# A change to a kernel

A Trainium2 kernel in Tile. Each change is traced through the code before it is run; then its result is given, and at the end why.

## The inputs

From the reference program:

~~~python
D_MODEL = 1024
BATCH = 1
SEQ = 1024
DEPTH = 2
N_MIXERS = 2
N_META = 16
EXPAND = 2
E_POOL = EXPAND * D_MODEL
POOL_WINDOWS = (2, 4, 8, 16)
N_POOL_GROUPS = len(POOL_WINDOWS)
POOL_GROUP_DIM = E_POOL // N_POOL_GROUPS
E_HGRN = EXPAND * D_MODEL
HGRN_HEAD_DIM = 128
N_HGRN_HEADS = E_HGRN // HGRN_HEAD_DIM
CHUNK = 64
PAD_FRONT = (-N_META) % CHUNK
N_POOL_LAYERS = (DEPTH + 1) // 2
N_HGRN_LAYERS = DEPTH // 2
EPS = 1e-6
kernel_name = "hybrid_pool_hgrn2_meta"
_drawn_inputs = setup_inputs
def setup_inputs(seed: int = 0) -> dict:
    key = jax.random.key(seed)
    ks = jax.random.split(key, 12)
    nrm = jax.random.normal
    f32 = jnp.float32
    return {
        "x": nrm(ks[0], (BATCH, SEQ, D_MODEL), f32),
        "meta_tokens": nrm(ks[1], (N_META, D_MODEL), f32),
        "norm_w": 1.0 + 0.05 * nrm(ks[2], (DEPTH, D_MODEL), f32),
        "pool_w_in": nrm(ks[3], (N_POOL_LAYERS, D_MODEL, 2 * E_POOL), f32) * D_MODEL ** -0.5,
        "pool_w_grp": nrm(ks[4], (N_POOL_LAYERS, N_POOL_GROUPS, POOL_GROUP_DIM, POOL_GROUP_DIM), f32) * POOL_GROUP_DIM ** -0.5,
        "pool_scale": 1.0 + 0.1 * nrm(ks[5], (N_POOL_LAYERS, E_POOL), f32),
        "pool_w_out": nrm(ks[6], (N_POOL_LAYERS, E_POOL, D_MODEL), f32) * E_POOL ** -0.5,
        "hgrn_w_in": nrm(ks[7], (N_HGRN_LAYERS, D_MODEL, 4 * E_HGRN), f32) * D_MODEL ** -0.5,
        "hgrn_lb_logits": 1.0 + 0.5 * nrm(ks[8], (DEPTH, E_HGRN), f32),
        "hgrn_o_norm": 1.0 + 0.05 * nrm(ks[9], (N_HGRN_LAYERS, E_HGRN), f32),
        "hgrn_w_out": nrm(ks[10], (N_HGRN_LAYERS, E_HGRN, D_MODEL), f32) * E_HGRN ** -0.5,
        "final_norm_w": 1.0 + 0.05 * nrm(ks[11], (D_MODEL,), f32),
    }
def setup_inputs(seed=0):
    import zlib
    import numpy as np
    out = dict(_drawn_inputs(seed))
    spreads = {}
    factors = {}
    for name, (base, spread) in spreads.items():
        noise = np.random.default_rng([zlib.crc32(name.encode()), seed]).standard_normal(out[name].shape)
        drawn = base * np.exp(spread * noise) if base else spread * noise
        out[name] = __import__('jax').numpy.asarray(drawn.astype(out[name].dtype))
    for name, factor in factors.items():
        out[name] = (out[name] * factor).astype(out[name].dtype)
    return out
~~~

## The kernel

This version passes the check below. Parts that the changes do not touch are left out, as marked.

~~~python
from contextlib import ExitStack
import concourse.bass as bass
import concourse.tile as tile
from concourse import mybir
from concourse.masks import make_identity
from concourse._compat import with_exitstack
F32 = mybir.dt.float32
F32R = mybir.dt.float32r
U8 = mybir.dt.uint8
AF = mybir.ActivationFunctionType
ALU = mybir.AluOpType
P = 128
D = 1024
KD = D // P
META = 16
SEQ = 1024
L = META + SEQ
NT = SEQ // P
E = 2048
ME = E // P
WINDOWS = (2, 4, 8, 16)
HEADS = 16
EPS = 1e-6
CH = 260
PT = 2 * CH
TP = (
# ... lines 27 to 29 left out
TT = [(0, META)] + [(META + i * P, P) for i in range(NT)]
PRODUCTS = ("P1", "P2", "P6", "P5", "P7", "P3", "P4")
OPENS = ("P1", "P2", "P5")
BANK_A = ("P1", "P6", "P7", "P4")
PIECES = {
# ... lines 35 to 37 left out
LOOK = 3
LB_MIN = -3.4
# ... lines 40 to 56 left out
):
    nc = tc.nc
    vec, act, pool, pe = nc.vector, nc.scalar, nc.gpsimd, nc.tensor
    mul, add, sub = ALU.mult, ALU.add, ALU.subtract
    cst = ctx.enter_context(tc.tile_pool(name="cst", bufs=1))
    wp = ctx.enter_context(tc.tile_pool(name="wp", bufs=1))
    un = ctx.enter_context(tc.tile_pool(name="un", bufs=1))
    ps_mm = ctx.enter_context(tc.tile_pool(name="ps_mm", bufs=3, space=bass.MemoryType.PSUM))
    ps_at = ctx.enter_context(tc.tile_pool(name="ps_at", bufs=2, space=bass.MemoryType.PSUM))
    dr = ctx.enter_context(tc.tile_pool(name="dr", bufs=1, space=bass.MemoryType.DRAM))
    x = x.rearrange("b l d -> (b l) d")
    outf = out.rearrange("b l d -> (b l) d")
    h_dram = dr.tile([SEQ, D], F32, tag="h", name="h_dram")
    u_dram = dr.tile([ME, P, L], F32, tag="u", name="u_dram")
    s_dram = dr.tile([ME, P, L], F32, tag="s", name="s_dram")
    g_dram = dr.tile([HEADS, P, L], F32, tag="g", name="g_dram")
    a_dram = dr.tile([HEADS, P, SEQ], F32, tag="a", name="a_dram")
    def unit(name, dtype=F32, n=L):
        return un.tile([P, n], dtype, tag="u", name=name, bufs=36)
    def half(name):
        return un.tile([P, 2, CH], F32, tag="h", name=name, bufs=8)
    def load_tokens(p, i, ht=None):
        t0, tn = TP[p][i]
        ht = unit("ht") if ht is None else ht
        nc.sync.dma_start(ht[:tn, :D], meta_tokens if t0 == 0 else x[t0 - META : t0 - META + tn])
        return ht
    def mmbanks():
        return ps_mm.tile([P, 2, 512], F32, tag="mm", name="mm")
    def atbank():
        return ps_at.tile([P, 512], F32, tag="at", name="at")
    ident = cst.tile([P, P], F32, tag="ident", name="ident")
    make_identity(nc, ident)
    nhalf = cst.tile([P, 16], F32, tag="nhalf", name="nhalf")
    pool.memset(nhalf, -0.5)
    invc = cst.tile([P, 16], F32, tag="invc", name="invc")
    for i in range(15):
        pool.memset(invc[:, i : i + 1], 1.0 / (i + 1))
    m32 = cst.tile([P, 512], U8, tag="m32", name="m32")
    def rstd_into(r, ssq, tn, n, dim):
        vec.tensor_scalar(r[:tn, :n], ssq[:tn, :n], 1.0 / dim, EPS, mul, add)
        pool.tensor_tensor(r[:tn, :n], r[:tn, :n], nhalf[:tn, :n], ALU.pow)
    def small(name, bufs=4):
        return cst.tile([P, 16], F32, tag=name, name=name, bufs=bufs)
    def rawtile():
        return wp.tile([P, 1024], F32, tag="raw", name="raw", bufs=3)
    keep = [cst.tile([P, L], F32, tag=f"keep{i}", name=f"keep{i}") for i in range(2)]
    rows0 = []
    vr = [rawtile()[:48, :P], rawtile()[:32, :P]]
    nc.sync.dma_start(vr[0][0:32], hgrn_lb_logits.rearrange("a (k p) -> (a k) p", p=P))
    nc.sync.dma_start(vr[0][32:48], norm_w.rearrange("a (k p) -> (a k) p", p=P))
    nc.sync.dma_start(vr[1][0:16], pool_scale.rearrange("a (k p) -> (a k) p", p=P))
    nc.sync.dma_start(vr[1][16:32], hgrn_o_norm.rearrange("a (k p) -> (a k) p", p=P))
    for i in (1, 2):
        rows0.append(load_tokens(0, i, keep[i - 1]))
    vecs = cst.tile([P, 80], F32, tag="vecs", name="vecs")
    nw = [vecs[:, 32:40], vecs[:, 40:48]]
    pscale = vecs[:, 48:64]
    onorm = vecs[:, 64:80]
    for v, o in ((vr[0], 0), (vr[1], 48)):
        n = v.shape[0]
        b = atbank()
        pe.transpose(out=b[:, :n], in_=v, identity=ident[:n, :n])
        vec.tensor_copy(vecs[:, o : o + n], b[:, :n])
    lbd = cst.tile([P, 16], F32, tag="lbd", name="lbd")
    vec.tensor_tensor(lbd, vecs[:, 16:32], vecs[:, 0:16], sub)
    lm = small("lm", 1)
    vec.tensor_reduce(lm[:, 0:1], lbd, op=ALU.min, axis=mybir.AxisListType.X)
    fps = atbank()
    pe.transpose(out=fps[:1, :P], in_=lm[:, 0:1], identity=ident)
    vec.tensor_reduce(lm[0:1, 1:2], fps[:1, :P], op=ALU.min, axis=mybir.AxisListType.X)
    vec.tensor_scalar(lm[0:1, 2:3], lm[0:1, 1:2], LB_MIN, None, ALU.is_ge)
    flag = cst.tile([1, 1], mybir.dt.int32, tag="flag", name="flag")
    vec.tensor_copy(flag, lm[0:1, 2:3])
    lb = cst.tile([P, 16], F32, tag="lb", name="lb")
    oml = cst.tile([P, 16], F32, tag="oml", name="oml")
    act.activation(lb, lbd, AF.Sigmoid)
    vec.tensor_scalar(oml, lb, -1.0, 1.0, mul, add)
    def split(hi, lo, src):
        act.copy(hi, src)
        vec.tensor_tensor(lo, src, hi.bitcast(F32), sub)
    def by4(ap):
        return ap.rearrange("p (s c t) -> p s c t", s=2, c=2)
    def whole(fast):
        now, due = [0], {}
        def later(k, fn):
            due.setdefault(now[0] + k, []).append(fn)
        raw_views, raws, feed, fed = [], {}, [], []
        def rawid(view):
            raw_views.append(view)
            return len(raw_views) - 1
        def ensure(i):
            for j in range(len(raws), min(i + 1, len(raw_views))):
                raws[j] = rawtile()
                v = raw_views[j]
                nc.sync.dma_start(raws[j].rearrange("p (a b) -> p a b", b=v.shape[2]), v)
        limit, spare = [7], [2]
        def fill():
            while feed and len(fed) < LOOK and limit[0] > 0:
                fed.append(feed.pop(0)())
                limit[0] -= 1
        def need():
            if not fed:
                fed.append(feed.pop(0)())
                limit[0] -= 1
            return fed.pop(0)
        def tick():
            now[0] += 1
            for fn in due.pop(now[0] - 1, []):
                fn()
            fill()
        def wslot():
            if spare[0] > 0:
                spare[0] -= 1
                return unit("w", F32R)[:, :1024].rearrange("p (h k) -> p h k", h=2)
            return wp.tile([P, 2, 512], F32R, tag="w", name="w", bufs=5)
        def split_w(src):
            w = wslot()
            if len(src.shape) == 3:
                hi, lo = (w[:, i].rearrange("p (a b) -> p a b", b=src.shape[2]) for i in range(2))
            else:
                hi, lo = w[:, 0], w[:, 1]
            split(hi, lo, src)
            return w
        def pair(view1, view2):
            i1, i2 = rawid(view1), rawid(view2)
            st = {}
            def blocks():
                r1, r2 = raws[i1], raws[i2]
                return r1[:, :512], r1[:, 512:], r2[:, :512], r2[:, 512:]
            def p1():
                ensure(i2)
                return split_w(blocks()[0])
            def p2():
                return split_w(blocks()[1])
            def p6():
                a11, a12, a21, a22 = blocks()
                s1, s2 = (half(n).rearrange("p a b -> p (a b)")[:, :512] for n in ("S1", "S2"))
                st["s1"], st["s2"] = s1, s2
                vec.tensor_tensor(s1, a21, a22, add)
                vec.tensor_tensor(s2, s1, a11, sub)
                return split_w(s2)
            def p5():
                ensure(i2 + 1)
                return split_w(st["s1"])
            def p7():
                a11, a12, a21, a22 = blocks()
                vec.tensor_tensor(a21, a11, a21, sub)
                return split_w(a21)
            def p3():
                a11, a12, a21, a22 = blocks()
                vec.tensor_tensor(a12, a12, st["s2"], sub)
                return split_w(a12)
            def p4():
                ensure(i2 + 2)
                return split_w(blocks()[3])
            feed.extend((p1, p2, p6, p5, p7, p3, p4))
        T = {n: [None, None] for n in PRODUCTS}
        def make_T(p, hn):
            d = {}
            def put(name, srcs):
                hi, lo = (unit(f"T{s}", F32R).rearrange("p (k t) -> p k t", k=4) for s in "hl")
                for i, s in enumerate(srcs):
                    n = s.shape[1]
                    split(hi[:, i * n : (i + 1) * n], lo[:, i * n : (i + 1) * n], s)
                T[name][p] = (hi, lo)
            def B(k, c):
                return [hn[2 * k + i].rearrange("p k (c t) -> p k c t", c=2)[:, :, c] for i in range(2)]
            def diff(name, xs, ys):
                t = unit("T").rearrange("p (k t) -> p k t", k=4)
                for i in range(2):
                    vec.tensor_tensor(t[:, 2 * i : 2 * i + 2], xs[i], ys[i], sub)
                d[name] = t
            def halves(t):
                return [t[:, 0:2], t[:, 2:4]]
            def s1():
                put("P1", B(0, 0))
            def s2():
                put("P2", B(1, 0))
            def s3():
                diff("1", B(0, 1), B(0, 0))
                diff("2", B(1, 1), halves(d["1"]))
                put("P6", [d["2"]])
            def s4():
                put("P5", [d["1"]])
                diff("4", B(1, 0), halves(d["2"]))
            def s5():
                diff("3", B(1, 1), B(0, 1))
                put("P7", [d["3"]])
            def s6():
                put("P3", B(1, 1))
                put("P4", [d["4"]])
            return [s1, s2, s3, s4, s5, s6]
        def tokens(p, w, ys=None, hts=None, lag=2):
            hn, held = [], {}
            def first(i):
                t0, tn = TP[p][i]
                o = t0 - p * PT
                ht, sq = hts.pop(0) if hts else load_tokens(p, i), unit("sq")
                ssq, r = small("ssq", 3), small("rstd", 4)
                if ys is not None:
                    for h in range(2):
                        b = atbank()
                        for k in range(4):
                            kk = h * 4 + k
                            pe.transpose(
                                out=b[:tn, k * P : (k + 1) * P], in_=ys[kk // 2][:, kk % 2, o : o + tn], identity=ident
                            )
                        hh = ht[:tn, h * 512 : h * 512 + 512]
                        vec.tensor_tensor(hh, hh, b[:tn], add)
                    if t0 > 0:
                        nc.sync.dma_start(h_dram[t0 - META : t0 - META + tn], ht[:tn, :D])
                act.activation(sq[:tn, :D], ht[:tn, :D], AF.Square, accum_out=ssq[:tn, 0:1])
                rstd_into(r, ssq, tn, 1, D)
                if ys is None and p == 0:
                    dg = cst.tile([P, P], F32, tag="Vm", name="dg", bufs=2)
                    pool.tensor_scalar(dg[:tn, :tn], ident[:tn, :tn], r[:tn, 0:1], None, mul)
                    held[i] = ht, dg
                else:
                    act.activation(sq[:tn, :D], ht[:tn, :D], AF.Copy, scale=r[:tn, 0:1])
                    held[i] = sq, None
            def second(i):
                if not hn:
                    hn.extend(unit("hn").rearrange("p (k t) -> p k t", k=2) for _ in range(4))
                t0, tn = TP[p][i]
                o = t0 - p * PT
                xt, dg = held.pop(i)
                b = mmbanks().rearrange("p h (k t) -> p (h k) t", t=P)
                for k in range(KD):
                    xk = xt[:tn, k * P : (k + 1) * P]
                    if dg is None:
                        pe.transpose(out=b[:, k, :tn], in_=xk, identity=ident[:tn, :tn])
                    else:
                        pe.matmul(b[:, k, :tn], lhsT=xk, rhs=dg[:tn, :tn], start=True, stop=True)
                for j in range(4):
                    ks = slice(2 * j, 2 * j + 2)
                    if j == 0 or (j == 2 and (ys is not None or p == 1)):
                        for k in (2 * j, 2 * j + 1):
                            act.activation(hn[j][:, k % 2, o : o + tn], b[:, k, :tn], AF.Copy, scale=w[:, k : k + 1])
                    else:
                        ww = w[:, ks].unsqueeze(2).to_broadcast([P, 2, tn])
                        vec.tensor_tensor(hn[j][:, :, o : o + tn], b[:, ks, :tn], ww, mul)
            n = len(TP[p])
            order = (1, 2, 0, 3, 4) if ys is None and p == 0 else range(n)
            steps = []
            for i in range(n + lag):
                def step(i=i):
                    if i < n:
                        first(order[i])
                    if i >= lag:
                        second(order[i - lag])
                steps.append(step)
            return steps + make_T(p, hn)
        def products(passes, m, m2, kept=None):
            s = slice(passes[0], passes[-1] + 1)
            a = x_ = None
            for i, name in enumerate(PRODUCTS):
                if kept is not None and len(kept) == 7:
                    w = kept[i]
                    if i >= 2:
                        limit[0] += 1
                else:
                    w = need()
                    if kept is not None:
                        kept.append(w)
                if name == "P1":
                    a = mmbanks()
                elif name == "P2":
                    x_ = mmbanks()
                b = a if name in BANK_A else x_
                for p in passes:
                    th, tl = T[name][p]
                    for k in range(4):
                        ks = slice(k * P, (k + 1) * P)
                        o = b[:, p, :CH]
                        first = name in OPENS and k == 0
                        kw = dict(skip_group_check=True)
                        pe.matmul(o, lhsT=w[:, 0, ks], rhs=th[:, k], start=first, stop=False, **kw)
                        pe.matmul(o, lhsT=w[:, 0, ks], rhs=tl[:, k], start=False, stop=False, **kw)
                        pe.matmul(o, lhsT=w[:, 1, ks], rhs=th[:, k], start=False, stop=k == 3, **kw)
                bs = b[:, s, :CH]
                if name in ("P1", "P6", "P5"):
                    t = half(name)
                    act.copy(t[:, s], bs)
                    if name == "P1":
                        p1 = t
                    elif name == "P6":
                        u2 = t
                    else:
                        p5 = t
                elif name == "P2":
                    m(s, 0, bs, p1[:, s])
                elif name == "P7":
                    m2(s, 1, bs, p5[:, s])
                elif name == "P3":
                    m(s, 1, bs, u2[:, s])
                else:
                    m2(s, 0, bs, None)
                tick()
        w_in0 = pool_w_in[0].rearrange("(k p) n -> p k n", p=P)
        def cols(w, t):
            return w[:, :, t * P : (t + 1) * P]
        def make_mask():
            mt = unit("mt")[:, :512]
            mv = mt.rearrange("p (c b i) -> p c b i", c=4, b=4)
            pool.memset(mt, 1.0)
            pool.affine_select(mv, mv, [[0, 4], [-32, 4], [0, 32]], ALU.is_ge, 0.0, base=0, channel_multiplier=1)
            pool.affine_select(mv, mv, [[0, 4], [32, 4], [1, 32]], ALU.is_ge, 0.0, base=0, channel_multiplier=-1)
            pool.tensor_copy(m32, mt)
        def v_gate(t):
            v, sg = unit("v"), unit("sg")
            v4, s4 = by4(v), by4(sg)
            done = [0]
            def put_v(s, c, bs, other):
                vec.tensor_tensor(v4[:, s, c], other, bs, add)
                done[0] += s.stop - s.start
                if done[0] == 4:
                    later(1, lambda: pooled(t, v))
            def put_g(s, c, bs, other):
                sig = half("sig")[:, s]
                o = s4[:, s, c]
                if other is not None:
                    vec.tensor_tensor(o, other, bs, add)
                    src = o
                else:
                    src = bs
                act.activation(sig, src, AF.Sigmoid)
                vec.tensor_tensor(o, src, sig, mul)
                if c == 0:
                    if s.start == 0 and s.stop == 2:
                        nc.sync.dma_start(s_dram[t], sg)
                    else:
                        nc.sync.dma_start(s_dram[t][:, s.start * PT : s.stop * PT], sg[:, s.start * PT : s.stop * PT])
            return put_v, put_g
        def pooled(t, v):
            win = WINDOWS[t // 4]
            s, step = v, 1
            while step < win:
                d = unit("d")
                act.copy(d[:, :step], s[:, :step])
                vec.tensor_tensor(d[:, step:], s[:, step:], s[:, : L - step], add)
                s = d
                step *= 2
            n = win - 1
            vec.tensor_tensor(s[:, :n], s[:, :n], invc[:, :n], mul)
            vec.tensor_tensor(s[:, :n], s[:, :n], v[:, :n], sub)
            vec.scalar_tensor_tensor(s[:, n:], s[:, n:], 1.0 / win, v[:, n:], mul, sub)
            nc.sync.dma_start(u_dram[t], s)
        ready_u = {}
        def group(p, g):
            us = []
            for k in range(4):
                ur = half("ur").rearrange("p a b -> p (a b)")
                nc.sync.dma_start(ur, u_dram[g * 4 + k][:, p * PT : (p + 1) * PT])
                u = unit("u", F32R).rearrange("p (h t) -> p h t", h=2)
                split(u[:, 0], u[:, 1], ur)
                us.append(u)
            ready_u[p, g] = us
        def grp_stage(p):
            a = {}
            for g in range(4):
                us = ready_u.pop((p, g))
                for j in range(4):
                    w = need()
# ... lines 420 to 423 left out
                    mm3(ps, w, us, True, True)
                    vec.scalar_tensor_tensor(sg, ps[:, :, :CH], pscale[:, m : m + 1], sg, mul, mul)
                    at = unit("a", F32R).rearrange("p (h t) -> p h t", h=2)
                    split(at[:, 0], at[:, 1], sg.rearrange("p a b -> p (a b)"))
                    a[m] = at
                    if j == 0 and g < 3:
                        group(p, g + 1)
                    tick()
            return a
        def mm3(ps, w, xs, first, last):
            for k in range(4):
                ks = slice(k * P, (k + 1) * P)
                for c in range(2):
                    cs = slice(c * CH, (c + 1) * CH)
                    o = ps[:, c, :CH]
                    pe.matmul(o, lhsT=w[:, 0, ks], rhs=xs[k][:, 0, cs], start=first and k == 0, stop=False)
                    pe.matmul(o, lhsT=w[:, 0, ks], rhs=xs[k][:, 1, cs], start=False, stop=False)
                    pe.matmul(o, lhsT=w[:, 1, ks], rhs=xs[k][:, 0, cs], start=False, stop=last and k == 3)
        def out_stage(p, a):
            hs = []
            for m in range(KD):
                if m % 2 == 0:
                    hs.append(unit("h").rearrange("p (k t) -> p k t", k=2))
                if m == 5 and p == 0:
                    group(1, 0)
                if m == 5 and p == 1:
                    ahead.extend(load_tokens(1, i) for i in range(3))
                ps = mmbanks()
                for q in range(4):
# ... lines 453 to 456 left out
        def feed_grp():
            for g in range(4):
                gv = pool_w_grp[0, g].rearrange("(k p) n -> p k n", p=P)
                for jj in range(2):
                    i = rawid(gv[:, :, jj * 256 : jj * 256 + 256])
                    def one(i=i, j=0):
                        ensure(i + 1)
                        return split_w(raws[i].rearrange("p (k b) -> p k b", k=4)[:, :, j * P : (j + 1) * P])
                    feed.extend((one, lambda one=one: one(j=1)))
        def feed_out():
            ov = pool_w_out[0].rearrange("(k p) d -> p k d", p=P)
            for m in range(KD):
                for kk in range(2):
                    i = rawid(ov[:, kk * 8 : kk * 8 + 8, m * P : (m + 1) * P])
                    def one(i=i, j=0):
                        ensure(i + 1)
                        return split_w(raws[i][:, j * 512 : j * 512 + 512])
                    feed.extend((one, lambda one=one: one(j=1)))
        w_in1 = hgrn_w_in[0].rearrange("(k p) n -> p k n", p=P)
        def view1(t):
            return [cols(w_in1, "qfig".index(part) * ME + t // 2) for part in ("qg", "fi")[t % 2]]
        last = []
        def mixer1(steps):
            masks = {}
            def blocks(ap, h):
                v = ap.rearrange("p (b two i) -> p b two i", two=2, i=h)
                return v[:, :, 0], v[:, :, 1]
            def consumer(part, n, st):
                if part == "q":
                    Qf = unit("Q")
                    st["Q"] = Qf[:, META:]
                    q4 = by4(Qf)
                    def put(s, c, bs, other):
                        o = q4[:, s, c]
                        sig = half("sig")[:, s]
                        src = bs
                        if other is not None:
                            vec.tensor_tensor(o, other, bs, add)
                            src = o
                        act.activation(sig, src, AF.Sigmoid)
                        vec.scalar_tensor_tensor(o, src, oml[:, n : n + 1], sig, mul, mul)
                elif part == "f":
                    st["F"], st["K"] = unit("F"), unit("K")
                    f4, k4 = by4(st["F"]), by4(st["K"])
                    def put(s, c, bs, other):
                        o = f4[:, s, c]
                        src = bs
                        if other is not None:
                            vec.tensor_tensor(o, other, bs, add)
                            src = o
                        act.activation(k4[:, s, c], src, AF.Sigmoid, scale=-1.0)
                        act.activation(o, src, AF.Sigmoid)
                        vec.tensor_scalar(o, o, oml[:, n : n + 1], lb[:, n : n + 1], mul, add)
                elif part == "i":
                    st["ti"] = unit("ti")
                    t4 = by4(st["ti"])
                    def put(s, c, bs, other):
                        o = t4[:, s, c]
                        if other is not None:
                            vec.tensor_tensor(o, other, bs, add)
                        else:
                            act.copy(o, bs)
                else:
                    def put(s, c, bs, other):
                        o, sig = half("g")[:, s], half("sig")[:, s]
                        src = bs
                        if other is not None:
                            vec.tensor_tensor(o, other, bs, add)
                            src = o
                        act.activation(sig, src, AF.Sigmoid)
                        vec.tensor_tensor(o, src, sig, mul)
                        nc.sync.dma_start(by4(g_dram[n])[:, s, c], o)
                return put
            def advance(Q, K, h, fcur, fnext):
                nq, nk = Q.shape[1] // (2 * h), K.shape[1] // (2 * h)
                qe, qo = blocks(Q, h)
                ke, ko = blocks(K, h)
                fe, fo = blocks(fcur, 1)
                vec.tensor_tensor(ke, ke, fo[:, fo.shape[1] - nk :].broadcast_to([P, nk, h]), mul)
                vec.tensor_tensor(qo, qo, fe[:, fe.shape[1] - nq :].broadcast_to([P, nq, h]), mul)
                vec.tensor_tensor(fnext, fe[:, :, 0], fo[:, :, 0], mul)
            def rect(Q, ke, h):
                b = atbank().rearrange("p (c i) -> p c i", i=P)
                q2 = Q.rearrange("p (c b two i) -> p c b two i", c=NT // 2, two=2, i=h)
                for c in range(NT // 2):
                    pe.matmul(b[:, c], lhsT=ke[:, c * P : (c + 1) * P], rhs=q2[:, c, :, 1], start=True, stop=True)
                A4 = A.rearrange("p (c d t) -> p c d t", d=2, t=P)
                for j in range(P // h):
                    d, s0 = divmod(2 * j * h, P)
                    js = slice(j * h, (j + 1) * h)
                    act.copy(A4[s0 : s0 + h, :, d, s0 + h : s0 + 2 * h], b[js, :, js])
            def evens(K0, h, ke):
                act.copy(ke.rearrange("p (b i) -> p b i", i=h), blocks(K0, h)[0])
            def intra_fast(Q, K, F, Fe):
                K0 = K[:, META:]
                F3, Z3 = (a.rearrange("p (b i) -> p b i", i=16) for a in (F, Zt))
                X = unit("X")
                iX = F
                en = cst.tile([P, 65, 2], F32, tag="en", name="en", bufs=2)
                ends, iends = en[:, :, 0:1], en[:, :, 1:2]
                ee, eo = ends[:, 1::2], ends[:, 2::2]
                def run():
                    vec.tensor_copy(Z3[:, :, 0], F3[:, :, 0])
                    vec.memset(F3[:, :, 0], 0.0)
                    vec.tensor_tensor_scan(X, F, Zt, 0.0, mul, add)
                    act.copy(ends, X.rearrange("p (b i) -> p b i", i=16)[:, :, 15:16])
                def inv(i):
                    s = slice(i * CH, (i + 1) * CH)
                    vec.reciprocal(iX[:, s], X[:, s])
                def scale_q():
                    vec.tensor_tensor(Q, Q, X[:, META:], mul)
                def scale_k():
                    act.copy(iends, iX.rearrange("p (b i) -> p b i", i=16)[:, :, 15:16])
                    vec.tensor_tensor(K, K, iX, mul)
                    vec.tensor_scalar(K[:, :META], K[:, :META], ends[:, 0], None, mul)
                def scale_e():
                    qe, ke = blocks(Q, 16)[0], blocks(K0, 16)[0]
                    vec.tensor_tensor(qe, qe, iends[:, 1::2].broadcast_to([P, 32, 16]), mul)
                    vec.tensor_tensor(ke, ke, ee.broadcast_to([P, 32, 16]), mul)
                def score(b0):
                    b = atbank()
                    for c in range(4):
                        cs = slice((b0 + c) * P, (b0 + c + 1) * P)
                        pe.matmul(b[:, c * P : (c + 1) * P], lhsT=K0[:, cs], rhs=Q[:, cs], start=True, stop=True)
                    vec.copy_predicated(A[:, b0 * P : b0 * P + 512], m32, b)
                def to32():
                    q32, k32 = (a.rearrange("p (b i) -> p b i", i=32) for a in (Q, K0))
                    vec.tensor_tensor(k32, k32, eo.broadcast_to([P, 32, 32]), mul)
                    vec.tensor_tensor(q32, q32, ee.broadcast_to([P, 32, 32]), mul)
                    vec.tensor_tensor(Fe[:, 24:56], ee[:, :, 0], eo[:, :, 0], mul)
# ... lines 587 to 593 left out
                def band(prod, masked):
                    nn = prod.shape[1]
                    ph, pl = masks["hl"][:, P : P + 256], masks["hl"][:, P + 256 : P + 512]
                    for o in range(0, nn, 256):
                        split(ph, pl, prod[:, o : o + 256])
                        b = atbank()[:, :256]
                        pe.matmul(b, lhsT=masks["ones"], rhs=ph, start=True, stop=False)
                        pe.matmul(b, lhsT=masks["ones"], rhs=pl, start=False, stop=True)
                        masked(o, b)
# ... lines 603 to 629 left out
            def scan(n, Q, K, F, ti):
                K0 = K[:, META:]
                Fe = cst.tile([P, 64], F32, tag="Fe", name="Fe", bufs=2)
                dec = Fe[:, 16:24]
                tl = {}
                def turn_v():
                    V = tl["V"] = unit("V")[:, :SEQ].rearrange("p (c v) -> p c v", v=P)
                    Vm = tl["Vm"] = cst.tile([P, P], F32, tag="Vm", name="Vm", bufs=2)
# ... lines 638 to 648 left out
                def e32():
                    tl["KE"] = unit("KE")[:, :SEQ].rearrange("p (h t) -> p h t", h=2)
                    evens(K0, 32, tl["KE"][:, 0])
                def l32():
                    rect(Q, tl["KE"][:, 0], 32)
                    advance(Q, K0, 32, Fe[:, 24:56], Fe[:, 0:16])
                    evens(K0, 64, tl["KE"][:, 1])
                def l64():
                    rect(Q, tl["KE"][:, 1], 64)
                    advance(Q, K0, 64, Fe[:, 0:16], dec)
                def turn_k():
                    KT = tl["KT"] = unit("KT")[:, :SEQ].rearrange("p (c v) -> p c v", v=P)
# ... lines 661 to 671 left out
                def states():
                    KT, V, Vm = tl["KT"], tl["V"], tl["Vm"]
                    S = tl["S"] = unit("S")[:, :SEQ].rearrange("p (c v) -> p c v", v=P)
# ... lines 675 to 688 left out
                def outs():
                    S, V = tl["S"], tl["V"]
# ... lines 691 to 696 left out
                    for b0 in (0, 4):
# ... lines 698 to 704 left out
                        for c in range(4):
                            cc = b0 + c
                            sq = cst.tile([P, P], F32, tag="sqo", name="sqo")
                            act.activation(sq, on[b0 // 4][:, c], AF.Square, accum_out=ssq[:, cc : cc + 1])
                    rstd_into(r, ssq, P, NT, P)
                def normed():
                    on, r = tl["on"], tl["r"]
                    for cc in range(NT):
                        o = on[cc // 4][:, cc % 4]
                        act.activation(o, o, AF.Copy, scale=r[:, cc : cc + 1])
                def gated():
                    on = tl["on"]
                    og = unit("og")[:, :SEQ]
                    for b0 in (0, 4):
                        b = atbank()
                        for c in range(4):
                            pe.transpose(out=b[:, c * P : (c + 1) * P], in_=on[b0 // 4][:, c], identity=ident)
                        s = slice(b0 * P, b0 * P + 512)
                        vec.scalar_tensor_tensor(og[:, s], b, onorm[:, n : n + 1], tl["g"][b0 // 4], mul, mul)
                    if n < HEADS - 1:
                        nc.sync.dma_start(a_dram[n], og)
                    else:
                        last.append(og)
                do = {
                    "turn_v": turn_v, "turn_k": turn_k, "states": states, "outs": outs, "normed": normed, "gated": gated,
                    "e32": e32, "l32": l32, "l64": l64,
                }
                if fast:
                    do.update(intra_fast(Q, K, F, Fe))
                else:
                    do["score0"] = lambda: intra(Q, K, F, Fe)
                for name, k in PIECES.items():
                    if name in do:
                        later(k, do[name])
            spread(steps)
            st = {}
            puts = [[consumer(part, 0, st) for part in parts] for parts in ("qg", "fi")]
            for p in range(2):
                for put in puts:
                    products((p,), *put)
                if p == 0:
                    flush()
            A = keep[0][:, :SEQ]
            pool.memset(A, 0.0)
            if fast:
                Zt = keep[1]
                pool.memset(Zt, 0.0)
            else:
                masks["hl"] = unit("hl", F32R)
                masks["ones"] = masks["hl"][:, :P]
                pool.memset(masks["ones"].bitcast(F32), 1.0)
                mu = keep[1][:, :768].bitcast(U8)
                mt = unit("mt")[:, :512]
                for i, h in enumerate((1, 2, 4, 8, 16)):
                    nb = 64 // h
                    mv = mt.rearrange("p (c b i) -> p c b i", c=8, b=nb)
                    pool.memset(mt, 1.0)
                    pool.affine_select(mv, mv, [[0, 8], [-2 * h, nb], [0, h]], ALU.is_ge, 0.0, base=0, channel_multiplier=1)
                    pool.affine_select(mv, mv, [[0, 8], [2 * h, nb], [0, h]], ALU.is_ge, 0.0, base=h - 1, channel_multiplier=-1)
                    masks[h] = mu[:, i * 512 : (i + 1) * 512]
                    pool.tensor_copy(masks[h], mt)
                masks["diag"] = mdiag = mu[:, 2560:3072].rearrange("p (a b) -> p a b", b=P)
                for c in range(4):
                    pool.tensor_copy(mdiag[:, c], ident)
            for n in range(HEADS):
                if n > 0:
                    st = {}
                    for parts in ("qg", "fi"):
                        products((0, 1), *[consumer(part, n, st) for part in parts])
                scan(n, st["Q"], st["K"], st["F"], st["ti"])
            out1()
        def out1():
            wo, ready = {}, {}
            ROUNDS = ((0, 3), (3, 3), (6, 2))
            fnw = unit("fnw")
            nc.sync.dma_start(fnw[:, :D], final_norm_w.partition_broadcast(P))
            def prep(r, n):
                if (r, n) == (0, HEADS - 1):
                    flush()
                if r == 0:
                    raw = rawtile()
                    nc.sync.dma_start(raw, hgrn_w_out[0, n * P : (n + 1) * P])
                    wh, wl = unit("woh", F32R), unit("wol", F32R)
                    split(wh[:, :D], wl[:, :D], raw)
                    wo[n] = (wh, wl)
                t0, nt = ROUNDS[r]
                ts = slice(t0 * P, (t0 + nt) * P)
                if n < HEADS - 1:
                    ar = half("ar").rearrange("p a b -> p (a b)")[:, : nt * P]
                    nc.sync.dma_start(ar, a_dram[n][:, ts])
                else:
                    ar = last[0][:, ts]
                w = wslot()
                split(w[:, 0, : nt * P], w[:, 1, : nt * P], ar)
                return w
            todo = [(r, n) for r in range(len(ROUNDS)) for n in range(HEADS)]
            nxt = [0]
            def fetch(upto):
                while nxt[0] < min(upto, len(todo)):
                    ready[todo[nxt[0]]] = prep(*todo[nxt[0]])
                    nxt[0] += 1
            def proj(ps, w, n, i):
                wh, wl = wo[n]
                ts = slice(i * P, (i + 1) * P)
                for nh in range(2):
                    s = slice(nh * 512, nh * 512 + 512)
                    pe.matmul(ps[i][nh], lhsT=w[:, 0, ts], rhs=wh[:, s], start=n == 0, stop=False)
                    pe.matmul(ps[i][nh], lhsT=w[:, 0, ts], rhs=wl[:, s], start=False, stop=False)
                    pe.matmul(ps[i][nh], lhsT=w[:, 1, ts], rhs=wh[:, s], start=False, stop=n == HEADS - 1)
            for r, (tt0, nt) in enumerate(ROUNDS):
                ps = {}
                for n in range(HEADS - 3):
                    fetch(r * HEADS + n + 3)
                    w = ready.pop((r, n))
                    for i in range(nt):
                        if n == 0:
# ... lines 821 to 825 left out
                fetch((r + 1) * HEADS + 2)
                late = [ready.pop((r, n)) for n in range(HEADS - 3, HEADS)]
                for i in range(nt):
                    t0 = (tt0 + i) * P
                    h, sq = unit("hres"), unit("sq")
                    nc.sync.dma_start(h[:, :D], h_dram[t0 : t0 + P])
                    for j, w in enumerate(late):
                        proj(ps, w, HEADS - 3 + j, i)
                    ssq, rs = small("ssq", 3), small("rstd", 4)
                    for nh in range(2):
                        s = slice(nh * 512, nh * 512 + 512)
                        vec.tensor_tensor(h[:, s], h[:, s], ps[i][nh], add)
                        act.activation(sq[:, s], h[:, s], AF.Square, accum_out=ssq[:, nh : nh + 1])
                    vec.tensor_tensor(ssq[:, 2:3], ssq[:, 0:1], ssq[:, 1:2], add)
                    rstd_into(rs, ssq[:, 2:3], P, 1, D)
                    for nh in range(2):
                        s = slice(nh * 512, nh * 512 + 512)
                        vec.scalar_tensor_tensor(h[:, s], h[:, s], rs[:, 0:1], fnw[:, s], mul, mul)
                        nc.sync.dma_start(outf[t0 : t0 + P, s], h[:, s])
        def spread(steps, gap=1, first=0):
            for i, fn in enumerate(steps):
                later(first + i * gap, fn)
        def flush():
            while due:
                now[0] += 1
                for fn in due.pop(now[0] - 1, []):
                    fn()
        def early(n, tiles, view):
            for t in list(range(n)) * 2 + list(range(n, tiles)):
                pair(*view(t))
        early(0, ME, lambda t: (cols(w_in0, t), cols(w_in0, ME + t)))
        for _ in range(2):
            feed_grp()
            feed_out()
        early(2, 2 * HEADS, view1)
        hts = [[*rows0, load_tokens(0, 0), load_tokens(0, 3), load_tokens(0, 4)]]
        ensure(1)
        hts.append([load_tokens(1, i) for i in range(len(TP[1]))])
        with tc.manual_schedule(engines={mybir.EngineType.Activation, mybir.EngineType.DVE}):
            for i, fn in enumerate(tokens(0, nw[0], hts=hts[0], lag=1)):
                fn()
                if i > len(TP[0]):
                    for _ in range(2 if i == len(TP[0]) + 6 else 1):
                        fed.append(feed.pop(0)())
                        limit[0] -= 1
        if fast:
            later(40, make_mask)
        spread(tokens(1, nw[0], hts=hts[1]))
        c0, kept = v_gate(0), []
        products((0,), *c0, kept)
        flush()
        products((1,), *c0, kept)
        limit[0] = len(feed)
        for t in range(1, ME):
            if t == ME - 1:
                later(3, lambda: group(0, 0))
            products((0, 1), *v_gate(t))
        flush()
        a = grp_stage(0)
        ahead = []
        hs = out_stage(0, a)
        spread(tokens(0, nw[1], hs), 2)
        a = grp_stage(1)
        hs = out_stage(1, a)
        flush()
        mixer1(tokens(1, nw[1], hs, ahead, 3))
    go = nc.values_load(flag[0:1, 0:1], min_val=0, max_val=1)
    with tc.If(go > 0) as fork:
        whole(True)
    with fork.Else():
        whole(False)
_INS = [
# ... lines 898 to 900 left out
_OUTS = [((1, 1024, 1024), "float32")]
def kernel(**inputs):
# ... lines 903 to 909 left out
    for name in _INS:
        a = _np.ascontiguousarray(inputs[name])
        arrays[f"in_{name}_dram"] = a
        args.append(nc.dram_tensor(f"in_{name}_dram", a.shape, _mybir.dt.from_np(a.dtype), kind="ExternalInput").ap())
    for i, (shape, dtype) in enumerate(_OUTS):
        dt = _mybir.dt.from_np(_np.dtype(dtype))
        args.append(nc.dram_tensor(f"out_{i}_dram", shape, dt, kind="ExternalOutput").ap())
    with _tile.TileContext(nc) as tc:
        kernel_body(tc, *args)
    r = _run(nc, [arrays], core_ids=[0])
    got = tuple(r.results[0][f"out_{i}_dram"] for i in range(len(_OUTS)))
    return got[0]
~~~

## The check

Each version is built for the chip and then run in the instruction-level simulator with its race detector on. The run must end, and the outputs must be finite and agree with the reference within bounds. A version can fail by a data race, a semaphore race, a deadlock, NaN or inf, wrong values, a read of memory that it has not written, or a refusal by the build. The simulator fills memory that was never written with NaN and refuses most reads of bytes that still belong to an earlier tile. Tile gives a tile its slot at its first write; tiles of one tag take their slots in the order in which the code first writes them, while other ready work may be reordered; a deadlock over slots is found when the kernel is built. The race detector takes semaphore waits and drains, with what follows from them, as order. Queue order serves between TensorE's matmuls and transposes, except in the row-tile case below; on another engine it does not order a compute instruction's write after an earlier compute instruction's read, whatever the distance. It also counts as data races, when nothing orders them, two engines on one PSUM bank and 32-partition quadrant, reads included; two matmuls from different row tiles of one tiling mode into one bank and quadrant; and two Pool instructions in which different Q7 cores both read or both write the same 16 partitions, the cores being counted from each operand's start partition. A wait on an engine's compute instruction covers its earlier compute instructions. Most reads of SBUF or PSUM bytes last written under another tensor's name are refused, padding included.

## Change 1, to the kernel above

~~~diff
--- before.py
+++ after.py
@@ -92,8 +92,8 @@
     for i in range(15):
         pool.memset(invc[:, i : i + 1], 1.0 / (i + 1))
     m32 = cst.tile([P, 512], U8, tag="m32", name="m32")
-    def rstd_into(r, ssq, tn, n, dim):
-        vec.tensor_scalar(r[:tn, :n], ssq[:tn, :n], 1.0 / dim, EPS, mul, add)
+    def rstd_into(r, ssq, tn, n, dim, eng=vec):
+        eng.tensor_scalar(r[:tn, :n], ssq[:tn, :n], 1.0 / dim, EPS, mul, add)
         pool.tensor_tensor(r[:tn, :n], r[:tn, :n], nhalf[:tn, :n], ALU.pow)
     def small(name, bufs=4):
         return cst.tile([P, 16], F32, tag=name, name=name, bufs=bufs)
@@ -131,9 +131,20 @@
     oml = cst.tile([P, 16], F32, tag="oml", name="oml")
     act.activation(lb, lbd, AF.Sigmoid)
     vec.tensor_scalar(oml, lb, -1.0, 1.0, mul, add)
+    lows = [None]
     def split(hi, lo, src):
         act.copy(hi, src)
-        vec.tensor_tensor(lo, src, hi.bitcast(F32), sub)
+        def low():
+            vec.tensor_tensor(lo, src, hi.bitcast(F32), sub)
+        if lows[0] is None:
+            low()
+        else:
+            lows[0].append(low)
+    def begun(fn):
+        lows[0] = got = []
+        r = fn()
+        lows[0] = None
+        return r, got
     def by4(ap):
         return ap.rearrange("p (s c t) -> p s c t", s=2, c=2)
     def whole(fast):
@@ -228,30 +239,29 @@
                 d[name] = t
             def halves(t):
                 return [t[:, 0:2], t[:, 2:4]]
-            def s1():
-                put("P1", B(0, 0))
-            def s2():
-                put("P2", B(1, 0))
-            def s3():
+            def d12():
                 diff("1", B(0, 1), B(0, 0))
                 diff("2", B(1, 1), halves(d["1"]))
-                put("P6", [d["2"]])
-            def s4():
-                put("P5", [d["1"]])
+            def d4():
                 diff("4", B(1, 0), halves(d["2"]))
-            def s5():
+            def d3():
                 diff("3", B(1, 1), B(0, 1))
-                put("P7", [d["3"]])
-            def s6():
-                put("P3", B(1, 1))
-                put("P4", [d["4"]])
-            return [s1, s2, s3, s4, s5, s6]
+            return {
+                "P1": lambda: put("P1", B(0, 0)), "P2": lambda: put("P2", B(1, 0)), "d12": d12,
+                "P6": lambda: put("P6", [d["2"]]), "P5": lambda: put("P5", [d["1"]]), "d4": d4, "d3": d3,
+                "P7": lambda: put("P7", [d["3"]]), "P3": lambda: put("P3", B(1, 1)), "P4": lambda: put("P4", [d["4"]]),
+            }
+        T_STEPS = (("P1",), ("P2",), ("d12", "P6"), ("P5", "d4"), ("d3", "P7"), ("P3", "P4"))
         def tokens(p, w, ys=None, hts=None, lag=2):
             hn, held = [], {}
             def first(i):
                 t0, tn = TP[p][i]
                 o = t0 - p * PT
-                ht, sq = hts.pop(0) if hts else load_tokens(p, i), unit("sq")
+                if hts is None:
+                    ht = load_tokens(p, i)
+                else:
+                    ht = hts.pop(0) if isinstance(hts, list) and hts else hts[i] if hts else load_tokens(p, i)
+                sq = unit("sq")
                 ssq, r = small("ssq", 3), small("rstd", 4)
                 if ys is not None:
                     for h in range(2):
@@ -266,7 +276,7 @@
                     if t0 > 0:
                         nc.sync.dma_start(h_dram[t0 - META : t0 - META + tn], ht[:tn, :D])
                 act.activation(sq[:tn, :D], ht[:tn, :D], AF.Square, accum_out=ssq[:tn, 0:1])
-                rstd_into(r, ssq, tn, 1, D)
+                rstd_into(r, ssq, tn, 1, D, vec if ys is not None else pool)
                 if ys is None and p == 0:
                     dg = cst.tile([P, P], F32, tag="Vm", name="dg", bufs=2)
                     pool.tensor_scalar(dg[:tn, :tn], ident[:tn, :tn], r[:tn, 0:1], None, mul)
@@ -295,18 +305,23 @@
                     else:
                         ww = w[:, ks].unsqueeze(2).to_broadcast([P, 2, tn])
                         vec.tensor_tensor(hn[j][:, :, o : o + tn], b[:, ks, :tn], ww, mul)
+            t = make_T(p, hn)
+            if lag is None:
+                return first, second, t
             n = len(TP[p])
-            order = (1, 2, 0, 3, 4) if ys is None and p == 0 else range(n)
             steps = []
             for i in range(n + lag):
                 def step(i=i):
                     if i < n:
-                        first(order[i])
+                        first(i)
                     if i >= lag:
-                        second(order[i - lag])
+                        second(i - lag)
                 steps.append(step)
-            return steps + make_T(p, hn)
-        def products(passes, m, m2, kept=None):
+            return steps + [lambda fs=fs: [t[f]() for f in fs] for fs in T_STEPS]
+        def products(*a):
+            for _ in product_steps(*a):
+                pass
+        def product_steps(passes, m, m2, kept=None):
             s = slice(passes[0], passes[-1] + 1)
             a = x_ = None
             for i, name in enumerate(PRODUCTS):
@@ -352,6 +367,7 @@
                 else:
                     m2(s, 0, bs, None)
                 tick()
+                yield
         w_in0 = pool_w_in[0].rearrange("(k p) n -> p k n", p=P)
         def cols(w, t):
             return w[:, :, t * P : (t + 1) * P]
@@ -858,23 +874,82 @@
             feed_grp()
             feed_out()
         early(2, 2 * HEADS, view1)
-        hts = [[*rows0, load_tokens(0, 0), load_tokens(0, 3), load_tokens(0, 4)]]
+        hts = {0: load_tokens(0, 0), 1: rows0[0], 2: rows0[1], 3: load_tokens(0, 3), 4: load_tokens(0, 4)}
         ensure(1)
-        hts.append([load_tokens(1, i) for i in range(len(TP[1]))])
+        hts1 = {i: load_tokens(1, i) for i in range(len(TP[1]))}
+        c0, kept = v_gate(0), []
         with tc.manual_schedule(engines={mybir.EngineType.Activation, mybir.EngineType.DVE}):
-            for i, fn in enumerate(tokens(0, nw[0], hts=hts[0], lag=1)):
-                fn()
-                if i > len(TP[0]):
-                    for _ in range(2 if i == len(TP[0]) + 6 else 1):
-                        fed.append(feed.pop(0)())
-                        limit[0] -= 1
+            first, second, t0 = tokens(0, nw[0], hts=hts, lag=None)
+            rows, sums, t1 = tokens(1, nw[0], hts=hts1, lag=None)
+            q0, q1 = product_steps((0,), *c0, kept), product_steps((1,), *c0, kept)
+            def end(got):
+                for fn in got:
+                    fn()
+            def tk(t, name):
+                return begun(t[name])[1]
+            def wt():
+                w, got = begun(feed.pop(0))
+                fed.append(w)
+                limit[0] -= 1
+                return got
+            last_row = None
+            for i in (1, 2, 0, 3, 4):
+                first(i)
+                if last_row is not None:
+                    second(last_row)
+                last_row = i
+            a, b = tk(t0, "P1"), wt()
+            second(last_row)
+            end(a), end(b)
+            a, b = tk(t0, "P2"), wt()
+            end(a), t0["d12"](), end(b)
+            next(q0)
+            a, b = tk(t0, "P6"), wt()
+            end(a), end(b)
+            a, b = tk(t0, "P5"), wt()
+            rows(0), rows(1)
+            end(a), t0["d4"](), end(b)
+            next(q0)
+            t0["d3"]()
+            a, b = tk(t0, "P7"), wt()
+            rows(2)
+            next(q0)
+            end(a), end(b), sums(0)
+            a = tk(t0, "P3")
+            b = tk(t0, "P4")
+            rows(3)
+            end(a), sums(1)
+            a = wt()
+            next(q0)
+            end(b), end(a)
+            a = wt()
+            rows(4), sums(2)
+            end(a)
+            next(q0)
+            sums(3), sums(4)
+            a = tk(t1, "P1")
+            next(q0)
+            end(a)
+            a = tk(t1, "P2")
+            next(q0)
+            end(a), t1["d12"]()
+            a = tk(t1, "P6")
+            next(q1)
+            t1["d4"](), end(a)
+            a = tk(t1, "P5")
+            t1["d3"](), end(a)
+            next(q1)
+            a = tk(t1, "P7")
+            b = tk(t1, "P3")
+            end(a)
+            next(q1)
+            end(b)
+            end(tk(t1, "P4"))
+            for _ in q1:
+                pass
+            next(q0, None)
         if fast:
-            later(40, make_mask)
-        spread(tokens(1, nw[0], hts=hts[1]))
-        c0, kept = v_gate(0), []
-        products((0,), *c0, kept)
-        flush()
-        products((1,), *c0, kept)
+            later(30, make_mask)
         limit[0] = len(feed)
         for t in range(1, ME):
             if t == ME - 1:
~~~

### Trace

1. The hunks in order.
- `rstd_into` gains `eng=vec`; its `tensor_scalar` on `r` and `ssq` (tags "rstd", "ssq") may run on Pool.
- `split` may defer its DVE subtraction; `begun` collects the deferred ones in `lows`.
- `make_T` returns a dict of pieces, and `T_STEPS` rebuilds the old six steps.
- `tokens` takes `hts` as a dict or a list; `first` passes `vec` or `pool`; `lag=None` returns `first, second, t`.
- `products` wraps the generator `product_steps`, which yields after each `tick()`.
- The front of `whole` is rewritten: token loads by dict, `c0, kept` earlier, and a hand-ordered interleaving of q0, q1, tokens, T splits and weight feeds (tags "u", "w", "h", "raw", "mm") inside `manual_schedule` for Activation and DVE. `make_mask` moves from 40 to 30.

2. `rstd_into` on Pool. Is the operand legal there? `ssq` and `r` are SBUF fp32 tiles from `cst`, so the PSUM ban does not apply. `ssq[:tn, 0:1]` is written by ACT's `accum_out` before it is read. The following `pool.tensor_tensor` reads the same partitions of `r` from 0, which are the same cores' slices. `nhalf` was memset at the start. Tile inserts the waits for both reads.

3. Deferred lows. Does `low` see the right `hi`, `lo`, `src`? They are parameters of that `split` call, so each closure binds its own. `begun` resets `lows[0] = None` before returning. Is every list ended before its product? For T P1 and w1, `end(a), end(b)` comes after `second(last_row)` and before the first `next(q0)`. T P2 and its weight are ended before that same `next(q0)`, and T P6 and its weight before the second. P7's two lists are ended only after the third `next(q0)`, which runs P6 of q0, not P7. For P3, `end(a)` precedes the fourth; P4's `b` is ended after the fourth, long before the seventh. The T lows close.

4. Token order. `first` runs on 1, 2, 0, 3, 4 with `second` one behind, as `lag=1` did. `held` then has at most two entries, and dg (tag "Vm", `bufs=2`) needs two. For pass 1, `dg` is None, because the condition asks `p == 0`. `hts` as a dict takes `hts[i]`; the later list `ahead` is popped and, once empty, falls to `load_tokens(p, i)`. No index is missing.

5. PSUM "mm" has three slots. q0's P1 takes one and P2 a second, both held to the last products. `sums` uses the third. The calls to `next(q0)` number seven before the first `next(q1)`: after d12, after d4, before `sums(0)`, before `end(b), end(a)`, before `sums(3)`, after t1 P1 begins, and after t1 P2 begins. So q0's P4 is issued before q1 opens its own `a`. That holds.

6. Weight feed, counted by hand. `limit, spare = [7], [2]` is unchanged, and `LOOK = 3`. `wt()` pops `feed` without testing `limit`, and subtracts one. `tick()` still calls `fill()`, whose condition is `len(fed) < LOOK and limit[0] > 0`.
- Two `wt()` calls: fed = [w1, w2], limit 5.
- First `next(q0)` (P1): `need()` takes w1, leaving fed = [w2]. Then `tick()` runs `fill()`: length 1 < 3 and limit 5, so w6 is popped; length 2 < 3, so w5 is popped. fed = [w2, w6, w5], limit 3.
- The `wt()` beside T P6 therefore pops w7 (limit 2), and the one beside T P5 pops w3 (limit 1). fed = [w2, w6, w5, w7, w3].
- Second `next(q0)` takes w2; four are left, so `fill` does nothing.
- The `wt()` beside T P7 pops w4: limit 0. All seven weights of tile 0 now exist.
- Third `next(q0)` takes w6.
- The next `a = wt()` pops the first closure of `pair` for tile 1, since `early(0, ME, ...)` feeds each tile once: limit -1. After the fourth product another `a = wt()` pops its p2: limit -2.
So seven `wt()` calls plus two fills make nine weights. In the old code all seven were popped before any `tick()`, limit stood at 0 and `fill` could not act.

7. Is order within `fed` damaged? No: pops are in feed order, and the products use w1, w2, w6, w5, w7, w3, w4 correctly. What about slots for weights eight and nine? `wslot()` gives the first two from "u" through `spare`; the rest come from `wp.tile(..., tag="w", bufs=5)`. Tile 0's w6, w5, w7, w3, w4 fill all five. Weight eight is the sixth tile of tag "w" and needs the slot of w6.

8. When is w6 free? `kept.append(w)` stores it, and q1 reads it again through `w = kept[i]` at i = 2. Its last reader is thus the P6 matmul of q1. The other four slots are held likewise, to q1's P5, P7, P3 and P4. That is what the code `if i >= 2: limit[0] += 1` accounts for: a slot opens only as q1 passes P6.

9. Can q1's P6 run before weight eight's first write? That write is `act.copy(hi, src)`, on Activation, traced between the third and fourth `next(q0)` and inside `manual_schedule` for Activation and DVE, which keeps the written order there. q1's P6 reads `T["P6"][1]`, whose hi part is an `act.copy` in `tk(t1, "P6")`, much later on Activation. It further depends on `rows(4)` and `sums(2)` to `sums(4)`, whose ACT work is also after the stalled copy. The cycle: copy of weight eight waits for the slot of w6, that waits for q1's P6 matmuls, those wait for a copy later on the same in-order engine. ScalarE's queue is strict FIFO by the Trainium skill's PSUM page, so nothing overtakes it once emitted; the builder meets the cycle first when assigning slots.

10. Remaining places. `limit[0] = len(feed)` after q1 repairs the counter only after the cycle. `make_mask` at `later(30, ...)` writes an `mt` of its own and `m32`, used only in scoring, so the earlier time harms nothing shown. `raws` with three buffers: raw 3 follows the last readers of raw 0, so tag "raw" adds no fault before this.

11. Weighing. The Pool rstd, deferred lows and PSUM sequence hold. The over-feeding is fixed by Python counters, not by timing: `fill()` within the first step takes two, the seven `wt()` calls take the rest, and a sixth "w" tile is asked for while five are held for q1. With ACT's written order this cannot resolve, and it should be met as a slot deadlock while building. The residual doubt is whether `manual_schedule` truly pins the order.

Verdict before the run: it deadlocks (chance of passing: 7 in 100).

### Result

The version deadlocked.

~~~text
DeadlockException: Deadlock detected!
Tile Vm_9647 (needed by I-9662, InstMemset from kernel.py::663) is waiting for a slot of tag 'Vm' (without tag= or offset=, a tile's tag is its name) of pool 'cst' (bufs=2); all of that tag's slots are held by Vm_8421, Vm_9023.
Tile raw_867 (needed by I-868, InstDMACopy from kernel.py::162) is waiting for a slot of tag 'raw' (without tag= or offset=, a tile's tag is its name) of pool 'wp' (bufs=3); all of that tag's slots are held by raw_331, raw_389, raw_776.
Tile w_466 (needed by I-467, InstTensorCopy from kernel.py::136) is waiting for a slot of tag 'w' (without tag= or offset=, a tile's tag is its name) of pool 'wp' (bufs=5); all of that tag's slots are held by w_328, w_333, w_340, w_348, w_391.
Tile mm_525 (needed by I-526, InstMatmult from kernel.py::297) is waiting for a slot of tag 'mm' (without tag= or offset=, a tile's tag is its name) of pool 'ps_mm' (bufs=3); all of that tag's slots are held by mm_309, mm_369, mm_493.
If the tiles on a line above must be live at the same time, raise bufs= for their tag or give some of them another tag.
  line 992, in kernel: with _tile.TileContext(nc) as tc:
~~~

## Trying a fix

Steps 6, 8 and 9 found it. `w_466` is weight eight; `w_328`, `w_333`, `w_340`, `w_348`, `w_391` are tile 0's w6, w5, w7, w3, w4, kept for q1. Its copy stalls Activation's written order. The `mm_525` line likely follows. The repair must stop `fill()` adding to seven `wt()` calls.

~~~diff
--- before.py
+++ after.py
@@ -161,5 +161,5 @@
                 v = raw_views[j]
                 nc.sync.dma_start(raws[j].rearrange("p (a b) -> p a b", b=v.shape[2]), v)
-        limit, spare = [7], [2]
+        limit, spare = [0], [2]
         def fill():
             while feed and len(fed) < LOOK and limit[0] > 0:
@@ -891,5 +891,4 @@
                 w, got = begun(feed.pop(0))
                 fed.append(w)
-                limit[0] -= 1
                 return got
             last_row = None
~~~

With the limit at 0 through q0, only the seven `wt()` calls feed, each before its product, and `fed` ends empty. The limit first rises at q1's P6, whose matmuls are traced before `fill()` takes weight eight, so the slot of w6 can open. The half S2 now lives across two products, but at most seven or eight tiles of tag "h" seem live. The hand order may still hide a second cycle or a late T piece; the recount found none. Chance of passing: 84 in 100.

The patched version passed the check.

The run confirms that the slot cycle is gone and that nothing behind it fails the check; the patched version was not run on a chip. The patch cures the fault for the check. It gives up the early fills of w6 and w5 after q0's P1 and any tile 1 weight before q1's P6; the hand order stays. Mending the two standalone `a = wt()` calls instead was not tried. That w_466 is weight eight follows from the code: all five of tile 0's tiles of tag "w" are kept for q1, so the first tile that has to wait for one of their slots is the sixth of the tag.

## Why change 1 failed

The rule comes from the code and the message: tag "w" has `bufs=5`, `spare` puts w1 and w2 in "u", and the other five weights of tile 0 stay until q1 reads them through `w = kept[i]`. A sixth "w" tile may therefore be first written, in Activation's written order, only behind the work that q1's P6 needs.

Before the change the seven weights were popped by hand before any `tick()`, so `limit` stood at 0 through q0, and `if i >= 2: limit[0] += 1` gave back one weight for each slot that q1 freed.

On a chip. The build stops while the instructions are being ordered, so no program exists and nothing reaches a chip.

The trace in hindsight. The verdict was right, and so was the forecast of the try. Steps 6 to 9 decided it. Recounted, one step is false, without weight for the verdict: step 10 speaks of an earlier time for `make_mask`, but `later(30, make_mask)` is now called after the fourteen ticks of q0 and q1, so it falls due at 44, among the later tiles, where the old `later(40, make_mask)` was run by the `flush()` before pass 1's products. Step 9's cycle relied on `manual_schedule` keeping Activation in written order, a guess about the builder that step 11 marked; the deadlock bears it out. Step 10's "raw" verdict survives: raw_867 is likely raw 5, held up by weights that could not proceed. Step 5's bank count survives too: mm_525 likely belongs to `sums(3)` and waits for `sums(2)`'s bank, whose evacuation stands behind the stalled copy. The patched version left the bank and "raw" lines alone and passed.

To carry over. When a prefetch is popped by hand beside an automatic refill, count both against the slots by stepping the counter through every call, and check that the extra tile's first write does not precede, on the same hand-ordered engine, the work that frees its slot.
